# A change to a kernel

A Trainium2 kernel in raw Bass. Each change is traced through the code before it is run; then its result is given, and at the end why.

## The inputs

From the reference program:

~~~python
D_MODEL = 2048
BATCH = 1
SEQ = 256
DEPTH = 1
ATTN_WIDTH = D_MODEL // 2
SSM_WIDTH = D_MODEL - ATTN_WIDTH
HEAD_DIM = 128
N_HEADS = ATTN_WIDTH // HEAD_DIM
ROT_DIM = HEAD_DIM // 4
ROPE_THETA = 500000.0
DILATED_PATTERNS = ((128, 1), (512, 4), (2048, 16))
ATT_BLOCK = 128
SSM_GROUP = 16
N_SSM_GROUPS = SSM_WIDTH // SSM_GROUP
SSM_STATE = 64
DT_MIN = 1e-3
DT_MAX = 1e-1
D_FF = -(-8 * D_MODEL // (3 * 256)) * 256
IN_WIDTH = 3 * ATTN_WIDTH + SSM_WIDTH
RMS_EPS = 1e-6
N_MEM = 256
LRU_WIDTH = D_MODEL
LRU_BLOCKS = 16
LRU_BLOCK_DIM = LRU_WIDTH // LRU_BLOCKS
CONV_WIDTH = 4
LRU_C = 8.0
N_Q_HEADS = 16
N_KV_HEADS = 4
Q_GROUP = N_Q_HEADS // N_KV_HEADS
WINDOW = 128
BLOCK = 128
N_X_HEADS = 4
X_HEAD_DIM = D_MODEL // N_X_HEADS
D_FF_2 = 4 * D_MODEL
N_BRANCH = 3
ROPE_THETA_2 = 10000.0
EPS = 1e-6
SPLITS = (LRU_WIDTH, LRU_WIDTH, N_Q_HEADS * HEAD_DIM, N_KV_HEADS * HEAD_DIM,
          N_KV_HEADS * HEAD_DIM, N_X_HEADS * X_HEAD_DIM, N_BRANCH * D_MODEL)
def setup_inputs(seed=0):
    out = dict(first_inputs(seed))
    for name, value in second_inputs(seed + 1).items():
        if name != "x":
            out[name + "_2"] = value
    return out
def setup_inputs(seed=0):
    import zlib
    import numpy as np
    out = dict(_drawn_inputs(seed))
    spreads = {}
    factors = {'norm1_g': 5.095,
     'a_re': 200.0,
     'log_dt': 2.679,
     'b_re': 12.067,
     'b_im': 12.04,
     'c_re': 11.556,
     'c_im': 12.088,
     'b_glu': 8.0,
     'norm2_g': 2.972,
     'norm_mem_2': 6.925,
     'br_f_2': 200.0,
     'bi_f_2': 190.862,
     'br_b_2': 200.0,
     'bi_b_2': 193.295,
     'attn_sink_2': 176.576,
     'conv_b_2': 8.0,
     'wr_f_2': 4.773,
     'wi_f_2': 2.736,
     'wr_b_2': 4.746,
     'wi_b_2': 2.699,
     'a_im': 3.06,
     'w_br_attn_2': 3.225}
    for name, (base, spread) in spreads.items():
        noise = np.random.default_rng([zlib.crc32(name.encode()), seed]).standard_normal(out[name].shape)
        drawn = base * np.exp(spread * noise) if base else spread * noise
        out[name] = __import__('jax').numpy.asarray(drawn.astype(out[name].dtype))
    for name, factor in factors.items():
        out[name] = (out[name] * factor).astype(out[name].dtype)
    return out
~~~

## The kernel

This version passes the check below. Parts that the changes do not touch are left out, as marked.

~~~python
import math
from contextlib import ExitStack
import numpy as np
import concourse.bass as bass
from concourse import mybir
D = 2048
T = 256
P = 128
KT = D // P
AW = 1024
HD = 128
H1 = AW // HD
# ... lines 13 to 35 left out
class At:
    def __init__(self, reg, k, c):
        self.reg, self.k, self.c = reg, k, c
    def __call__(self, mul=1, add=0):
        c = mul * self.c + add
        if self.reg is None:
# ... lines 42 to 52 left out
def wait(eng, sem, value):
    if not isinstance(value, int) or value > 0:
        eng.wait_ge(sem, value)
def ix(value, n=1):
    return slice(value, value + n) if isinstance(value, int) else bass.ds(value, n)
class Gemm:
    bodies_before = evacs_before = 0
    def __init__(self, w, bodies, unroll=1, blocks=1):
        self.w, self.bodies, self.unroll, self.blocks = w, bodies, unroll, blocks
        self.kt = w.shape[3] // GC
        self.first, self.evacs = Gemm.bodies_before, Gemm.evacs_before
# ... lines 64 to 78 left out
def program(nc, A, out):
# ... lines 80 to 94 left out
    lru_in, lru_gate = Gemm(A["w_lru_in"], 4), Gemm(A["w_lru_gate"], 4)
    in_q2 = Gemm(A["w_in_q2"], 4)
    in_k2, in_v2 = Gemm(A["w_in_k2"], 1), Gemm(A["w_in_v2"], 1)
    in_qm = Gemm(A["w_in_qm"], 4)
# ... lines 99 to 102 left out
    stages += [lru_in, lru_gate, in_q2, in_k2, in_v2, in_qm] + branches + [out2] + [g for pair in ffn2 for g in pair]
    ctx = ExitStack()
    with ctx:
# ... lines 106 to 118 left out
        Q2 = sb("late", [P, 4096])
        WK = sb("work", [P, 4096])
# ... lines 121 to 126 left out
        rms = sb("rms", [P, 2, T])
# ... lines 128 to 137 left out
        def vec(name, a=0, n=None):
            start, size = VEC[name]
            n = size - a if n is None else n
            return vecs[:, start + a:start + a + n] if isinstance(a, int) else vecs[:, bass.ds(a + start, n)]
        def view(buf, at, shape):
            n = int(np.prod(shape))
            v = buf[:, at:at + n]
            return v if len(shape) == 1 else v.rearrange("p (a b) -> p a b", b=shape[1])
        q2, wk = Q2, WK
        fcyc, kcyc, acyc = view(q2, 0, [T]), view(q2, 256, [T]), view(q2, 512, [T])
        sin_t = [view(q2, 768 + 512 * n, [T]) for n in range(2)]
        cos_t = [view(q2, 1024 + 512 * n, [T]) for n in range(2)]
        prod_c, prod_s = view(q2, 1792, [2, T]), view(q2, 2304, [2, T])
        state_g = view(q2, 2816, [2, T])
        state_h = [view(q2, 3328, [2, T]), masks[:, 1, :].rearrange("p (a t) -> p a t", a=2)]
        state_h += [gate_rows[:, n, :].rearrange("p (a t) -> p a t", a=2) for n in range(2)]
        c_stage = view(wk, 2816, [2, P])
        qk_rot, rot_tmp = view(wk, 0, [2, T]), view(wk, 512, [2, T])
        probs, probs_t = view(wk, 1024, [2, T]), view(wk, 1536, [2, T])
        v_stage = view(wk, 2048, [2, P])
        mem_raw = [view(wk, 0, [4, T]), view(wk, 1024, [4, T]), ZP[:, 24:28, :], ZP[:, 28:32, :]]
        b_raw = [view(q2, 0, [PAIRS, 32]), view(q2, 1024, [PAIRS, 32])]
        b_bar = [view(q2, 2048, [PAIRS, 32]), view(q2, 3072, [PAIRS, 32])]
        h_rows = H[:, :, :].rearrange("p a t -> p (a t)").rearrange("p (n d) -> p n d", n=2)
        hg_rows = Q2[:, :].rearrange("p (n d) -> p n d", n=2)
        final_row = ZP[:, KT:KT + UT, :].rearrange("p a t -> p (a t)")
        y_rows = ZP[:, 0:KT, :].rearrange("p a t -> p (a t)").rearrange("p (n d) -> p n d", n=2)
        yg_rows = ZP[:, KT:2 * KT, :].rearrange("p a t -> p (a t)").rearrange("p (n d) -> p n d", n=2)
        post_rows = [view(wk, 0, [D]), view(wk, D, [D])]
# ... lines 167 to 172 stand in the diff
        merged = ZP[:, KT:2 * KT, :].rearrange("p a t -> p (a t)").rearrange("p (n d) -> p n d", n=2)
        q_late = Q2[:, :].rearrange("p (a t) -> p a t", t=T)
        lru_xc = [view(wk, 1792 * n, [T]) for n in range(2)]
        lru_a = [view(wk, 1792 * n + 256, [2, T]) for n in range(2)]
        lru_w = [view(wk, 1792 * n + 768, [2, T]) for n in range(2)]
        lru_i = [view(wk, 1792 * n + 1280, [2, T]) for n in range(2)]
        lru_tmp = [view(wk, 3584, [2, T]), acc[:, :, :]]
        lru_weights = [masks[:, n, :].rearrange("p (m n) -> p m n", m=4) for n in range(2)]
        pos_raw, ang, ang_tmp = wk[:, 0:T], wk[:, 256:512], wk[:, 512:768]
        k2, v2 = view(wk, 0, [4, T]), view(wk, 1024, [2, 4 * P])
        q_rot, scores2 = view(wk, 2048, [T]), view(wk, 2304, [2, T])
        probs2_t, v2_stage = view(wk, 2816, [2, T]), view(wk, 3328, [2, P])
        probs2 = view(wk, 3584, [2, T])
        qm_stage, mk, mv = view(wk, 0, [4, T]), view(wk, 1024, [4, T]), view(wk, 2048, [4, GC])
        m_probs, m_probs_t = view(wk, 3072, [2, T]), view(wk, 3584, [2, T])
        values = ZP[:, 3 * UT:4 * UT, :].rearrange("p a t -> p (a t)").rearrange("p (k c) -> p k c", k=2)
        by_head = ZP[:, :, :].rearrange("p (a b) t -> p b a t", b=H1)
        def heads(h, first, n):
            v = by_head[:, ix(h()), first:first + n, :]
            return v.rearrange("p b a t -> p (b a) t") if n > 1 else v.rearrange("p b a t -> p (b a t)")
        def v_head(h):
            return values[:, :, ix(h(HD), HD)]
# ... lines 195 to 205 left out
        evac = [sem(f"evac{n}") for n in range(2)]
# ... lines 207 to 215 left out
        hi_done, lo_done, mm_done = sem("hi_done"), sem("lo_done"), sem("mm_done")
# ... lines 217 to 233 left out
        u_done, scans_done, dirs_summed, lru_y = sem("u_done"), sem("scans_done"), sem("dirs_summed"), sem("lru_y")
# ... lines 235 to 243 left out
        half_done, scaled, silu_scaled = sem("half_done"), sem("scaled"), sem("silu_scaled")
# ... lines 245 to 252 left out
        def parts_loaded(eng, q, i):
            wait(eng, bu_done, q(4, i - 1))
            step = in_scratch[ix(q()), 32 * i:32 * i + 32]
# ... lines 256 to 260 left out
        def _(sp):
            sp.dma_start(vecs[:, :], A["vecs"]).then_inc(vecs_in, 16)
            first_tile = {in_qk: 0, in_v: 2, mem_k: 3, mem_v: 5}
            def next_parts(g, b, j):
                q, half = b.halved().plus(first_tile[g]), b.c % 2
                if j == 2 and g is in_qk and b() == 0:
# ... lines 267 to 269 left out
                elif j == 1 and not (g is in_qk and b() == 0):
                    parts_loaded(sp, q, 2 * half + 1)
                if j == 5:
                    parts_loaded(sp, q.plus(half), 2 - 2 * half)
            for g in stages:
                if g is mem_k:
                    sp.wait_ge(late_out, 32)
                for b, _ in g.stretches(sp, peel=g in (in_u, in_qk, out_attn)):
                    for j in range(SLOTS):
                        if g is in_u and b() == 0 and j < 4:
                            sp.dma_start(H[:, 4 * j:4 * j + 4, :], A["x"][:, 4 * j:4 * j + 4, :]).then_inc(x_in[j], 16)
                        wait(sp, lo_done, b(SLOTS, SLOTS * g.first + j - RING + 1))
                        sp.dma_start(RAW[:, j % RING:j % RING + 1, 0:g.kt * GC],
                                     g.w[ix(b(2, j // UNITS)), j % UNITS].rearrange("a p n -> p a n"))\
# ... lines 284 to 286 left out
                        if g is out_attn and j % 4 == 2 and 2 * b() + j // 4 < 3:
                            parts_loaded(sp, At(None, 0, 7), 2 * b() + j // 4 + 1)
                        if g in branches and j == 4 and b.c % 2 == 0:
                            wait(sp, evac[1], b(1, g.evacs - 1))
                            sp.dma_start(bias_row[:, :], A["gate_bias_rows"][ix(b.halved()(1, 4 * branches.index(g)))]
# ... lines 292 to 298 left out
        def _(pe):
            def first_of(b):
                return isinstance(b(), int) and b() == 0
            def rows(g, b, j, operands, squared=False, rows_before=False):
# ... lines 303 to 305 left out
                if i == 0 and first_of(block.plus(-(block.c % 2))) and not rows_before:
                    pe.wait_ge(evac[block()], g.evacs)
                elif i == 0:
                    wait(pe, evac[0], block(1, g.evacs - 1))
                    wait(pe, evac[1], block(1, g.evacs - 1))
# ... lines 311 to 326 left out
            def units(g, b, j, operands, tokens_out=False, rows_before=False):
                wait(pe, lo_done, b(SLOTS, SLOTS * g.first + j + 1))
                per = UNITS // g.blocks
                group, i = b.times(g.blocks).plus(j // (2 * per)), j % per
                p = j // per % 2
                if i == 0 and rows_before and j < UNITS:
                    pe.wait_ge(evac[0], g.evacs - 1 + p)
                    pe.wait_ge(evac[1], g.evacs - 1 + p)
                elif i == 0:
                    wait(pe, evac[p], group(1, g.evacs))
                xh, xl, off = operands
                for n in range(2):
                    for k in range(g.kt):
                        kk = off + i * g.kt + k
                        first, end = i == 0 and k == 0, i == per - 1 and k == g.kt - 1
                        o = GP[:, 2 * p + n, 0:T]
                        if tokens_out:
                            cols = slice(k * GC, (k + 1) * GC)
                            wh, wl = HI[:, j % RING, cols], LO[:, j % RING, cols]
                            ah, al = xh[:, kk, n * P:(n + 1) * P], xl[:, kk, n * P:(n + 1) * P]
                            pe.matmul(o, ah, wh, start=first, stop=False)
                            pe.matmul(o, al, wh, start=False, stop=False)
                            mm = pe.matmul(o, ah, wl, start=False, stop=end)
                        else:
                            cols = slice(k * GC + n * P, k * GC + (n + 1) * P)
                            wh, wl = HI[:, j % RING, cols], LO[:, j % RING, cols]
                            pe.matmul(o, wh, xh[:, kk, :], start=first, stop=False)
                            pe.matmul(o, wh, xl[:, kk, :], start=False, stop=False)
                            mm = pe.matmul(o, wl, xh[:, kk, :], start=False, stop=end)
                mm.then_inc(mm_done, 1)
            def unit_pairs(g, b, j, rows_before):
                p = j // UNITS
                wait(pe, lo_done, b(SLOTS, SLOTS * g.first + j + 1))
                if j % UNITS == 0 and rows_before:
                    pe.wait_ge(evac[0], g.evacs - 1 + p)
                    pe.wait_ge(evac[1], g.evacs - 1 + p)
                elif j % UNITS == 0:
                    wait(pe, evac[p], b(1, g.evacs))
                for k in range(g.kt):
                    kk = (j % UNITS) * g.kt + k
                    first, end = j % UNITS == 0 and k == 0, j % UNITS == UNITS - 1 and k == g.kt - 1
                    for n in range(2):
                        cols = slice(k * GC + n * P, k * GC + (n + 1) * P)
                        pe.matmul(GP[:, 2 * p + n, :], HI[:, j % RING, cols], XS[:, kk, :, :].rearrange("p a t -> p (a t)"),
                                  start=first, stop=False)
                    for n in range(2):
                        cols = slice(k * GC + n * P, k * GC + (n + 1) * P)
                        mm = pe.matmul(GP[:, 2 * p + n, 0:T], LO[:, j % RING, cols], XS[:, kk, 0, :], start=False, stop=end)
                mm.then_inc(mm_done, 1)
# ... lines 376 to 391 left out
            def ssm(slot, b, q0):
                q, half = b.halved().plus(q0), b.c % 2
# ... lines 394 to 425 left out
            def rows_spread(n):
                pe.wait_ge(row_diag, n + 1)
                pe.matmul(bank_a[:, 0, :], ones[:, :], rms[:, 1, :], start=True, stop=True).then_inc(row_spread, 1)
# ... lines 429 to 436 left out
            def residual_turned(c, before, source):
                if before:
                    pe.wait_ge(hg_done, c + 1)
                else:
                    pe.wait_ge(evac[0], out_ssm.evacs + c + 1)
                    pe.wait_ge(evac[1], out_ssm.evacs + c + 1)
# ... lines 443 to 454 left out
            for b, _ in in_u.stretches(pe, peel=True):
                for j in range(SLOTS):
# ... lines 457 to 463 left out
                    units(in_u, b, j, x)
            for b, _ in in_qk.stretches(pe, peel=True):
                for j in range(SLOTS):
                    ssm(j, b, 0)
                    units(in_qk, b, j, x)
# ... lines 469 to 473 left out
            for b, _ in mem_k.stretches(pe, peel=True):
                for j in range(SLOTS):
# ... lines 476 to 479 left out
                    units(mem_k, b, j, u, rows_before=first_of(b))
# ... lines 481 to 486 left out
            for b, _ in out_attn.stretches(pe, peel=True):
                for j in range(SLOTS):
# ... lines 489 to 497 left out
                    rows(out_attn, b, j, x, rows_before=True)
            ssm_out(q7)
            for b, _ in glu.stretches(pe, peel=True):
                for j in range(SLOTS):
                    if j < 2:
                        pe.wait_ge(yl_done, (1, 3)[j])
                    units(glu, b, j, (XH, XL, UT), rows_before=True)
# ... lines 505 to 512 left out
            for n, (up, down) in enumerate(ffn1):
                for b, _ in up.stretches(pe, peel=True):
                    for j in range(SLOTS):
                        if n == 0 and first_of(b):
# ... lines 517 to 522 left out
                        unit_pairs(up, b, j, rows_before=first_of(b))
# ... lines 524 to 543 left out
            for b, _ in lru_in.stretches(pe, peel=True):
                for j in range(SLOTS):
                    if first_of(b):
                        if j == 1:
                            residual_turned(3, 4, hg_rows)
                        if j < 4:
# ... lines 550 to 556 stand in the diff
                    lru(j, b, 0)
                    units(lru_gate, b, j, x)
            for b, _ in in_q2.stretches(pe, peel=False):
                for j in range(SLOTS):
                    lru(j, b, 4)
                    units(in_q2, b, j, x)
# ... lines 563 to 572 stand in the diff
                    if slot == 4 * n + 2:
                        wait(pe, rope_done, h(1, H1 + 1))
                        wait(pe, masked, h(1, H1))
                        kv = k2[:, ix(b.halved()()), :].rearrange("p a t -> p (a t)")
                        for t in range(2):
# ... lines 578 to 599 left out
            def memory(slot, b):
                h, half = b.halved(), b.c % 2
                if slot == 6 and half == 0:
# ... lines 603 to 609 left out
                if slot == 3 and half == 1:
# ... lines 611 to 616 left out
                if slot == 5 and half == 1:
# ... lines 618 to 634 left out
            for n, g in enumerate(branches):
                for b, _ in g.stretches(pe, peel=True):
                    for j in range(SLOTS):
# ... lines 638 to 649 left out
                        rows(g, b, j, u if b.c % 2 else x, rows_before=n > 0)
            for b, _ in out2.stretches(pe, peel=True):
                for j in range(SLOTS):
# ... lines 653 to 656 left out
                    rows(out2, b, j, x, squared=True, rows_before=True)
# ... lines 658 to 667 left out
            for n, (up, down) in enumerate(ffn2):
                for b, _ in up.stretches(pe, peel=True):
                    for j in range(SLOTS):
                        if n == 0 and first_of(b):
                            if j == 0:
                                pe.wait_ge(y_sq, 8)
                                pe.wait_ge(evac[1], up.evacs)
# ... lines 675 to 680 left out
                            if j == 7:
                                pe.wait_ge(z_diag, 1)
                                pe.wait_ge(pre_lo, 4)
                                pe.matmul(bank_a[:, 0, :], ones[:, :], rms[:, 1, :], start=True, stop=True).then_inc(z_row, 1)
                        unit_pairs(up, b, j, rows_before=first_of(b))
# ... lines 686 to 699 left out
        def stream(eng, g, split, late, events, tail=None):
            for b, _ in g.stretches(eng, peel=True):
                for j in range(SLOTS):
                    split(g, b, j)
                    if j >= LAG:
                        events(j - LAG, b)
                    elif isinstance(b(), int) and b() == 0:
                        if late:
                            late[0](SLOTS - LAG + j, late[1])
                        if j == LAG - 1 and tail:
                            tail()
                    else:
                        events(SLOTS - LAG + j, b.before())
            return events, At(None, 0, g.bodies - 1)
        @block.scalar
        def _(act):
# ... lines 716 to 720 left out
            def upper(g, b, j):
# ... lines 722 to 733 left out
            def nothing(slot, b):
# ... lines 735 to 769 left out
            def in_u_events(slot, b):
# ... lines 771 to 776 left out
                if slot == 0 and b() == 1:
                    act.wait_ge(evac[1], in_u.evacs + 1)
# ... lines 779 to 827 left out
            def upper_out(h):
                wait(act, pv_done, h(1, 1))
                act.activation(XH[:, ix(h()), :], bank_a[:, 0:1, :], ACT.Copy).then_inc(oh_done, 1)
            def qk_events(slot, b):
                ssm(slot, b, 0)
                if b() == 0 and slot == 0:
                    act.wait_ge(evac[1], in_u.evacs + 2)
# ... lines 835 to 849 left out
            def mem_out(scratch, g, p, b):
                wait(act, evac[p], b(1, g.evacs + 1))
                act.dma_start(scratch[ix(b(2, p))].rearrange("a p k t -> p (a k) t"), mem_stage[p]).then_inc(memkv_out[p], 16)
# ... lines 853 to 890 left out
            def glu_events(slot, b):
                gidx, half = slot // 2, slot // 4
# ... lines 893 to 898 left out
                if slot in (3, 7):
                    act.wait_ge(gated, half + 1)
                    act.activation(UH[:, 4 * half:4 * half + 4, :], ZP[:, UT + 4 * half:UT + 4 * half + 4, :], ACT.Copy)\
                       .then_inc(gh_done, 1)
            late = stream(act, glu, upper, late, glu_events, tail=gelu_y)
# ... lines 904 to 913 left out
            def out_ssm_events(slot, b):
                if slot == 7:
                    for n in range(2):
                        act.wait_ge(evac[n], out_ssm.evacs + b() + 1)
# ... lines 918 to 922 left out
            late = stream(act, out_ssm, upper, late, blocks(out_ssm_events))
            act.wait_ge(ol_done, H1)
            act.dma_start(pos_raw.bitcast(i32), A["positions"]).then_inc(pos_in, 16)
            def half_out(g, b, slot, dst):
                wait(act, mm_done, b(SLOTS, SLOTS * g.first + slot + 1))
                p = slot // 4
                act.activation(dst, GP[:, 2 * p:2 * p + 2, T:2 * T], ACT.Copy).then_inc(half_done, 1)
            def gated_upper(b, first):
                wait(act, act_gated, b(1, first + 1))
                act.activation(UH[:, ix(b(2), 2), :], ZP[:, 6:8, :], ACT.Copy).then_inc(act_hi, 1)
            def up_events(g, first):
                def f(slot, b):
# ... lines 935 to 939 left out
                    if slot in (3, 7):
                        half_out(g, b, slot, ZP[:, 8:10, :])
# ... lines 942 to 951 left out
            def last_down_events(slot, b):
                if slot == 7:
                    for n in range(2):
                        act.wait_ge(evac[n], ffn1[2][1].evacs + b() + 1)
# ... lines 956 to 970 left out
            done = 0
            for n, (up, down) in enumerate(ffn1):
                late = stream(act, up, upper, late, up_events(up, done), tail=last_residual_hi if n == 0 else None)
                late = stream(act, down, upper, late, down_after(up, done, last_down_events if n == 2 else nothing),
                              tail=(second_constants, lru_constants, None)[n])
                done += up.bodies
# ... lines 977 to 988 left out
            def gelu_gate(b):
                wait(act, evac[0], b(1, lru_gate.evacs))
                wait(act, evac[1], b(1, lru_gate.evacs))
                t = gr[:, ix(b(4, -4), 4), :]
                act.activation(t, t, ACT.Gelu_apprx_tanh).then_inc(gr_done, 1)
            def lru(slot, b, before):
                c = b.plus(before)
                if slot == 3:
                    for n in range(2):
                        wait(act, lru_mm, c(2, n + 1))
                        wait(act, scans_done, c(2, n - 1))
# ... lines 1000 to 1004 left out
                if slot == 4:
                    wait(act, lru_y, c(2))
                    for n in range(2):
                        wait(act, sig_gates, c(2, n + 1))
                        for d in range(2):
                            ins = act.activation(lru_w[n][:, d, :], lru_a[n][:, d, :], ACT.Tanh, scale=small[:, 15, ix(c(2, 16 * d + n))])
                    ins.then_inc(gap_done, 1)
                    wait(act, gap_done, c(1, 1))
                    for n in range(2):
                        for d in range(2):
                            ins = act.activation(lru_a[n][:, d, :], lru_a[n][:, d, :], ACT.Exp, scale=small[:, 16, ix(c(2, 16 * d + n))])
# ... lines 1016 to 1025 left out
                if slot == 1 and isinstance(b(), int) and b() == 0:
                    gelu_gate(At(None, 0, 4))
                lru(slot, b, 4)
            def qm_events(slot, b):
                if slot == 5:
# ... lines 1031 to 1043 stand in the diff
                for n in range(2):
                    h = b.times(2).plus(-n)
                    if isinstance(h(), int) and not 0 <= h() < 16:
                        continue
                    if slot == 4 - 4 * n:
# ... lines 1049 to 1057 left out
                    if slot == 7 - 4 * n:
                        wait(act, pv_done, h(1, H1 + 1))
                        act.activation(q_late[:, ix(h()), :], bank_b[:, 0:1, :], ACT.Copy).then_inc(oh_done, 1)
            def v2_head(b, n):
                kv = b.halved() if n == 0 or b.c % 2 else b.plus(-2).halved()
                return v2[:, :, ix(kv(HD), HD)]
            def gates(n, slot, b):
                if slot == 5 and body_before(b, n):
                    (b, n) = body_before(b, n)
                    if b.c % 2 == 0:
                        for t in range(2):
                            wait(act, evac[t], b(1, branches[n].evacs + 1))
                        act.activation(gate_rows[:, :, :], gate_rows[:, :, :], ACT.Sigmoid).then_inc(gate_sig, 1)
            def memory(slot, b):
                h, half = b.halved(), b.c % 2
                if slot == 4 and half == 0:
                    wait(act, scores_done, h(1, HEADS))
                    act.activation(qm_stage[:, :, :], qm[:, ix(h(4), 4), :], ACT.Copy).then_inc(qm_staged, 1)
                if slot == 0 and half == 1:
# ... lines 1077 to 1081 left out
                if slot == 3 and half == 1:
                    wait(act, pt_done, h(1, HEADS + 1))
                    act.activation(m_probs_t[:, :, :], bank_a[:, :, :], ACT.Copy).then_inc(pt_copied, 1)
                if slot == 5 and half == 1:
                    wait(act, pv_done, h(1, HEADS + 1))
                    act.activation(qm[:, ix(h(4, 2), 2), :], bank_y[:, :, :], ACT.Copy)
                    act.activation(qm[:, ix(h(4), 2), :], bank_b[:, :, :], ACT.Copy).then_inc(oh_done, 1)
# ... lines 1089 to 1122 left out
            late = stream(act, branches[0], upper, late, branch_events(0))
            late = stream(act, branches[1], upper, late, branch_events(1), tail=operand(0, q_late, UH))
            late = stream(act, branches[2], upper, late, branch_events(2), tail=operand(1, qm, UH))
            def squares_of(g, source, before):
                def f(slot, b):
                    if g is out2 and slot == 2 and b() == 0:
                        merged_chunk(3)
                    if g is out2 and slot == 5 and b() == 3:
                        act.activation(row_cols[:, 2:3], consts[:, 0:1], ACT.Sqrt, bias=consts[:, 0:1])
                    if slot == 7:
                        for done, n in enumerate((1, 0) if g is out2 else (0, 1)):
                            src = source(b, n)
                            wait(act, y_sq, before + 2 * b() + done)
# ... lines 1136 to 1138 left out
            def in_bank(b, n):
                if n == 1:
                    act.wait_ge(mm_done, SLOTS * (out2.first + b() + 1))
                else:
                    act.wait_ge(evac[0], out2.evacs + b() + 1)
                return GP[:, 2 * (b() % 2) + n, :]
            def in_rows(b, n):
                act.wait_ge(evac[n], ffn2[3][1].evacs + b() + 1)
                return y_rows[:, n, 512 * b():512 * b() + 512]
            late = stream(act, out2, upper, late, squares_of(out2, in_bank, 0))
# ... lines 1149 to 1168 left out
            def squared_upper(b, p, first):
                wait(act, scaled, b(2, done + first + p + 1))
                act.activation(up_square, up_space, ACT.Square).then_inc(up_sq, 1)
                wait(act, up_sq, b(2, first + p + 1))
                act.activation(UH[:, ix(b(4, 2 * p), 2), :], up_square, ACT.Copy).then_inc(up_hi, 1)
# ... lines 1174 to 1197 left out
        def _(dve):
# ... lines 1199 to 1211 left out
            def row(v):
                return v.unsqueeze(1).to_broadcast([P, 2, T])
# ... lines 1214 to 1278 left out
            def input_roots(n):
                dve.wait_ge(in_root, n + 1)
                dst = (rms_col[:, 0, :], row_cols[:, 6:8])[n]
                link(dve.reciprocal(dst, row_cols[:, 4 * n + 2:4 * n + 4]))
                dve.wait_ge(ident_in, 16)
                diagonal(dst).then_inc(row_diag, 1)
            def scaled_out(g, b, slot, dst):
                o = taken(g, b, slot)
                dve.tensor_tensor(dst, o, row(rms[:, 0, :]), ALU.mult).then_inc(evac[slot // 4], 1)
# ... lines 1288 to 1322 left out
            def rotate_in(s, par):
# ... lines 1324 to 1327 left out
                dve.tensor_tensor(prod_s, bank_b[:, :, :], row(sin_t[par]), ALU.mult).then_inc(pq_done, 1)
            def scan_and_rotate_out(s, par):
# ... lines 1330 to 1336 left out
                dve.tensor_tensor(prod_s, state_g, row(sin_t[par]), ALU.mult).then_inc(pq2_done, 1)
# ... lines 1338 to 1354 left out
            def attention(slot, h):
                if slot == 3 and not (isinstance(h(), int) and h() == 0):
                    lower_out(h.before())
                if slot == 1:
# ... lines 1359 to 1363 left out
                    dve.tensor_tensor(qk_rot, qk, row(cos_sin[:, 0, :]), ALU.mult).then_inc(qk_sin, 1)
# ... lines 1365 to 1475 left out
            def glu_events(slot, b):
                if slot in (3, 7):
                    half = slot // 4
                    dve.wait_ge(evac[1], glu.evacs + half + 1)
                    t, y = slice(UT + 4 * half, UT + 4 * half + 4), slice(4 * half, 4 * half + 4)
                    dve.tensor_tensor(ZP[:, t, :], ZP[:, t, :], ZP[:, y, :], ALU.mult).then_inc(gated, 1)
                    dve.wait_ge(gh_done, half + 1)
# ... lines 1483 to 1498 left out
            def halves_added(b, slot, halves, dst, half):
                p = slot // 4
                wait(dve, half_done, b(2, halves + p + 1))
                dve.tensor_tensor(dst, GP[:, 2 * p:2 * p + 2, 0:T], half, ALU.add).then_inc(evac[p], 1)
            def product(g, b, first):
                wait(dve, evac[1], b(1, g.evacs + 1))
                wait(dve, silu_scaled, b(1, first + 1))
                dve.tensor_tensor(ZP[:, 6:8, :], ZP[:, 6:8, :], ZP[:, 4:6, :], ALU.mult).then_inc(act_gated, 1)
            def gated_lower(b, first):
                wait(dve, act_hi, b(1, first + 1))
                dve.tensor_tensor(UL[:, ix(b(2), 2), :], ZP[:, 6:8, :], UH[:, ix(b(2), 2), :].bitcast(f32),
                                  ALU.subtract).then_inc(act_lo, 1)
            def up_events(g, first):
                def f(slot, b):
# ... lines 1513 to 1519 left out
                    if slot in (3, 7):
                        halves_added(b, slot, 2 * first, ZP[:, 2 + slot - 3:4 + slot - 3, :], ZP[:, 8:10, :])
                    if slot == 4:
                        if early:
                            spread_copied(2)
                        wait(dve, evac[0], b(1, g.evacs + 1))
                        dve.tensor_tensor(ZP[:, 2:4, :], ZP[:, 2:4, :], row(rms[:, 0, :]), ALU.mult).then_inc(scaled, 1)
                    if slot == 6:
                        wait(dve, silu_done, b(1, first + 1))
                        dve.tensor_tensor(ZP[:, 4:6, :], ZP[:, 4:6, :], row(rms[:, 0, :]), ALU.mult).then_inc(silu_scaled, 1)
# ... lines 1530 to 1542 left out
            def last_down_events(slot, b):
                if isinstance(b(), int) and b() == 0:
                    last_of_up(slot, ffn1[2][0], ffn1[0][0].bodies + ffn1[1][0].bodies)
                if slot == 7:
# ... lines 1547 to 1550 left out
                    for n in range(2):
                        dve.wait_ge(evac[n], ffn1[2][1].evacs + b() + 1)
# ... lines 1553 to 1587 left out
            done = 0
            for n, (up, down) in enumerate(ffn1):
                late = stream(dve, up, lower, late, up_events(up, done), tail=last_residual_lower if n == 0 else None)
                late = stream(dve, down, lower, late, last_down_events if n == 2 else down_events(up, down, done),
                              tail=(second_constants, lru_constants, None)[n])
                done += up.bodies
            def last_block_lower():
                residual_lower(3, 4, "mix_pre")
            def block_norms(slot):
# ... lines 1597 to 1606 left out
                if slot == 2:
                    dve.wait_ge(mix_root, 1)
                    link(dve.reciprocal(row_cols[:, 6:8], row_cols[:, 6:8]))
                    tt(rms_col[:, 0, :], row_cols[:, 6:8], row_cols[:, 2:4], ALU.mult)
                    diagonal(rms_col[:, 0, :]).then_inc(row_diag, 1)
# ... lines 1612 to 1622 stand in the diff
                    for n in range(2):
                        src = xr[:, ix(c(2, n)), :].rearrange("p a t -> p (a t)")
                        def tap(k):
                            return vec("conv_w", c(2, 16 * k + n), 1)
                        v = lru_xc[n]
# ... lines 1628 to 1641 left out
            def scans(c):
# ... lines 1643 to 1645 left out
                for n in range(2):
                    wait(dve, u_done, c(2, n + 1))
                    dve.tensor_tensor_scan(lru_w[n][:, 0, :], lru_a[n][:, 0, :], lru_i[n][:, 0, :], 0.0, ALU.mult, ALU.add)
                    dve.tensor_tensor_scan(lru_w[n][:, 1, ::-1], lru_a[n][:, 1, ::-1], lru_i[n][:, 1, ::-1], 0.0, ALU.mult, ALU.add)\
                       .then_inc(scans_done, 1)
            def lru_gate_events(slot, b):
                lru(slot, b, 0)
                if slot in (3, 7):
                    scaled_out(lru_gate, b, slot, gr[:, ix(b(4, 2 * (slot // 4)), 2), :])
            def q2_events(slot, b):
                lru(slot, b, 4)
                if slot in (3, 7):
                    scaled_out(in_q2, b, slot, q_late[:, ix(b(4, 2 * (slot // 4)), 2), :])
            def k2_events(slot, b):
                if slot == 0:
                    scans(At(None, 0, 7))
# ... lines 1662 to 1668 stand in the diff
                    dve.tensor_tensor(v2[:, :, GC * p:GC * p + GC], o, col(rms_col[:, 0, :]), ALU.mult).then_inc(evac[p], 1)
            def qm_events(slot, b):
                if slot == 5:
                    wait(dve, lru_hi, b(1, 1))
                    t = ix(b(4), 4)
                    dve.tensor_tensor(UL[:, t, :], gr[:, t, :], UH[:, t, :].bitcast(f32), ALU.subtract).then_inc(lru_lo, 1)
                if slot == 2:
                    wait(dve, evac[1], in_k2.evacs + 1)
                    k, sin = k2[:, ix(b()), :].rearrange("p a t -> p (a t)"), cos_sin[:, 1, :]
                    dve.tensor_tensor(scores2[0:64, 0, :], k[64:128], sin[64:128], ALU.mult)
                    dve.tensor_tensor(scores2[64:128, 0, :], k[0:64], sin[0:64], ALU.mult)
                    dve.tensor_tensor(scores2[:, 1, :], k, cos_sin[:, 0, :], ALU.mult).then_inc(k_cos, 1)
# ... lines 1681 to 1687 stand in the diff
                    if slot == 4 * n:
                        q, sin = q_late[:, ix(h()), :].rearrange("p a t -> p (a t)"), cos_sin[:, 1, :]
                        dve.tensor_tensor(acc[0:64, 0, :], q[64:128], sin[64:128], ALU.mult)
                        dve.tensor_tensor(acc[64:128, 0, :], q[0:64], sin[0:64], ALU.mult)
                        dve.tensor_tensor(q_rot, q, cos_sin[:, 0, :], ALU.mult).then_inc(qk_sin, 1)
# ... lines 1693 to 1718 left out
            def memory(slot, b):
                h, half = b.halved(), b.c % 2
                if slot == 6 and half == 0:
# ... lines 1722 to 1726 left out
                if slot == 1 and half == 1:
# ... lines 1728 to 1731 left out
            def gates(n, slot, b, last=False):
# ... lines 1733 to 1744 left out
                elif slot == (0 if last else 3):
                    wait(dve, gate_sig, c(1, 4 * n + 1))
                    for t in range(2):
                        dst = merged[:, t, ix(c(512), 512)] if n == 0 else gate_rows[:, t, :]
                        dve.tensor_tensor(dst, gate_rows[:, t, :], GP[:, bank + t, :], ALU.mult).then_inc(evac[t], 1)
                if slot == (1 if last else 5) and b.c % 2 and n > 0:
                    for t in range(2):
                        wait(dve, evac[t], b(1, branches[n].evacs + 1))
                    m = merged[:, :, ix(c(512), 512)]
# ... lines 1754 to 1828 left out
            def sum_root():
                dve.wait_ge(z_root, 1)
                link(dve.reciprocal(row_cols[:, 6:8], row_cols[:, 6:8]))
                for n in range(2):
                    ins = dve.tensor_tensor(rms[:, 1, n * P:(n + 1) * P], ident[:, :], row_cols[:, 6 + n:7 + n].to_broadcast([P, P]), ALU.mult)
                ins.then_inc(z_diag, 1)
            def up2_events(g, first):
                def f(slot, b):
                    if slot == 2 and first == 0 and isinstance(b(), int) and b() == 0:
                        sum_root()
                    if slot == 1 and not (isinstance(b(), int) and b() == 0):
                        clipped(g, b.before(), 1)
# ... lines 1841 to 1847 stand in the diff
                    if slot == 5:
                        clipped(g, b, 0)
                    if slot == 7:
                        squared_lower(b, 0, first)
                return f
            def clipped(g, b, p):
                wait(dve, evac[p], b(1, g.evacs + 1))
                dve.scalar_tensor_tensor(up_space, up_space, 0.0, row(rms[:, 0, :]), ALU.max, ALU.mult).then_inc(scaled, 1)
            def squared_lower(b, p, first):
                wait(dve, up_hi, b(2, first + p + 1))
                t = ix(b(4, 2 * p), 2)
                dve.tensor_tensor(UL[:, t, :], up_square, UH[:, t, :].bitcast(f32), ALU.subtract).then_inc(up_lo, 1)
            def down2_events(g, n, up):
                def f(slot, b):
# ... lines 1862 to 1865 left out
                    if slot == 7:
# ... lines 1867 to 1873 left out
                        if n == 3:
                            if b() == 0:
                                dve.wait_ge(z_sq, 2)
                            for t in range(2):
                                dve.wait_ge(evac[t], g.evacs + b() + 1)
# ... lines 1879 to 1881 left out
            late = stream(dve, lru_in, lower, late, lru_in_events, tail=last_block_lower)
            late = stream(dve, lru_gate, lower, late, lru_gate_events)
            late = stream(dve, in_q2, lower, late, q2_events)
            late = stream(dve, in_k2, lower, late, k2_events)
            late = stream(dve, in_v2, lower, late, v2_events)
            late = stream(dve, in_qm, lower, late, qm_events)
# ... lines 1888 to 1890 left out
            late = stream(dve, branches[2], lower, late, branch_events(2), tail=operand(1, qm, UH, UL))
# ... lines 1892 to 1901 left out
        def _(pool):
# ... lines 1903 to 1911 left out
            def cycles(s):
                pool.tensor_tensor(fcyc, steps[:, :], small[:, 6, ix(s())].to_broadcast([P, T]), ALU.mult).then_inc(cyc_half, 1)
                wait(pool, cyc_half, s(1, 1))
                pool.tensor_tensor(kcyc, fcyc, consts[:, 2:3].to_broadcast([P, T]), ALU.add).then_inc(cyc_done, 1)
            def pair(q, i, last=False, last_but_one=False):
# ... lines 1917 to 1921 left out
                if i == 0 and not (isinstance(q(), int) and q() == 0):
                    pool.dma_start(c_stage[:, :, :], A["c_re_im"][ix(q())].rearrange("a p k n -> p (a k) n")).then_inc(cs_in, 16)
# ... lines 1924 to 1946 left out
            def lru(c, gelus, last=False):
# ... lines 1948 to 1950 left out
                if not last:
                    for n in range(2):
                        wait(pool, lru_mm, c(2, n + 1))
                        pool.dma_start(lru_weights[n], A["w_lru_gates"][ix(c(2, 2 + n))].rearrange("a p m n -> p (a m) n"))\
# ... lines 1955 to 1958 left out
                for n in range(2):
                    wait(pool, scans_done, c(2, n + 1))
                    pool.tensor_tensor(lru_w[n][:, 0, :], lru_w[n][:, 0, :], lru_w[n][:, 1, :], ALU.add).then_inc(dirs_summed, 1)
                for n in range(2):
                    wait(pool, dirs_summed, c(2, n + 1))
                    wait(pool, gr_done, gelus)
                    y = gr[:, ix(c(2, n)), :].rearrange("p a t -> p (a t)")
# ... lines 1966 to 2003 left out
def laid_out(i):
# ... lines 2005 to 2047 left out
    for name, (_, n) in VEC.items():
        if name == "sink":
            cols.append(np.broadcast_to(i["attn_sink_2"][0][None, :], (P, n)))
        elif name == "freq":
            half = HD // 2
# ... lines 2053 to 2096 left out
~~~

## The check

Each version is built for the chip and then run in the instruction-level simulator with its race detector on. The run must end, and the outputs must be finite and agree with the reference within bounds. A version can fail by a data race, a semaphore race, a deadlock, NaN or inf, wrong values, a read of memory that it has not written, or a refusal by the build. The simulator fills memory that was never written with NaN and refuses most reads of bytes that still belong to an earlier tile.

## Change 1, to the kernel above

~~~diff
--- before.py
+++ after.py
@@ -167,6 +167,7 @@
         stage_rows = ZP[:, 8:24, :].rearrange("p a t -> p (a t)").rearrange("p (n d) -> p n d", n=2)
         mem_stage = [view(wk, 3072, [2, T]), view(wk, 3584, [2, T])]
         up_space = masks[:, 1, :].rearrange("p (a t) -> p a t", a=2)
+        second_half, qm_half = view(wk, 2048, [2, T]), view(wk, 3072, [2, T])
         up_half, up_square = view(wk, 0, [2, T]), view(wk, 512, [2, T])
         xr, gr = ZP[:, 0:KT, :], ZP[:, KT:2 * KT, :]
         qm = ZP[:, 0:KT, :]
@@ -550,7 +551,7 @@
                             pe.wait_ge(res_lo, 4 + j + 1)
                         if j == 6:
                             root_spread(1)
-                    units(lru_in, b, j, x, rows_before=first_of(b))
+                    unit_pairs(lru_in, b, j, rows_before=first_of(b))
             pe.wait_ge(row_copied, 2)
             for b, _ in lru_gate.stretches(pe, peel=False):
                 for j in range(SLOTS):
@@ -563,10 +564,13 @@
             for g in (in_k2, in_v2):
                 for b, _ in g.stretches(pe, peel=True):
                     for j in range(SLOTS):
-                        units(g, b, j, x, tokens_out=g is in_v2)
+                        if g is in_k2:
+                            unit_pairs(g, b, j, rows_before=False)
+                        else:
+                            units(g, b, j, x, tokens_out=True)
             for b, _ in in_qm.stretches(pe, peel=True):
                 for j in range(SLOTS):
-                    units(in_qm, b, j, x)
+                    unit_pairs(in_qm, b, j, rows_before=False)
             def local(slot, b):
                 for n in range(2):
                     h = b.times(2).plus(n)
@@ -1031,13 +1035,22 @@
                     wait(act, lru_y, 16)
                     t = ix(b(4), 4)
                     act.activation(UH[:, t, :], gr[:, t, :], ACT.Copy).then_inc(lru_hi, 1)
+                if slot in (3, 7):
+                    half_out(in_qm, b, slot, qm_half)
             def lru_in_events(slot, b):
                 if isinstance(b(), int) and b() == 0:
                     block_roots(slot)
+                if slot in (3, 7):
+                    half_out(lru_in, b, slot, second_half)
+            def k2_events(slot, b):
+                if slot == 3:
+                    act.wait_ge(scans_done, 16)
+                if slot in (3, 7):
+                    half_out(in_k2, b, slot, second_half)
             late = stream(act, lru_in, upper, late, lru_in_events, tail=last_block_hi)
             late = stream(act, lru_gate, upper, late, lru_gate_events)
             late = stream(act, in_q2, upper, late, q2_events)
-            late = stream(act, in_k2, upper, late, nothing)
+            late = stream(act, in_k2, upper, late, k2_events)
             late = stream(act, in_v2, upper, late, nothing)
             late = stream(act, in_qm, upper, late, qm_events)
             def local(slot, b):
@@ -1612,11 +1625,15 @@
                 if slot == 3:
                     spread_copied(3)
                     dve.memset(small[:, 23, 5:6], 0.0).then_inc(row_copied, 2)
+            def halves_scaled(g, b, slot, halves, half, dst):
+                halves_added(b, slot, halves, dst, half)
+                wait(dve, evac[slot // 4], b(1, g.evacs + 1))
+                dve.tensor_tensor(dst, dst, row(rms[:, 0, :]), ALU.mult)
             def lru_in_events(slot, b):
                 if isinstance(b(), int) and b() == 0:
                     block_norms(slot)
                 if slot in (3, 7):
-                    scaled_out(lru_in, b, slot, xr[:, ix(b(4, 2 * (slot // 4)), 2), :])
+                    halves_scaled(lru_in, b, slot, 2 * done, second_half, xr[:, ix(b(4, 2 * (slot // 4)), 2), :])
             def lru(slot, b, before):
                 c = b.plus(before)
                 if slot == 0:
@@ -1662,7 +1679,7 @@
                 if slot == 3:
                     dve.wait_ge(lru_y, 16)
                 if slot in (3, 7):
-                    scaled_out(in_k2, b, slot, k2[:, 2 * (slot // 4):2 * (slot // 4) + 2, :])
+                    halves_scaled(in_k2, b, slot, 2 * done + 8, second_half, k2[:, 2 * (slot // 4):2 * (slot // 4) + 2, :])
             def v2_events(slot, b):
                 if slot in (3, 7):
                     o, p = taken(in_v2, b, slot), slot // 4
@@ -1681,7 +1698,7 @@
                     wait(dve, k_cos, b(1, 1))
                     dve.tensor_tensor(k, scores2[:, 0, :], scores2[:, 1, :], ALU.add).then_inc(k_roped, 1)
                 if slot in (3, 7):
-                    scaled_out(in_qm, b, slot, qm[:, ix(b(4, 2 * (slot // 4)), 2), :])
+                    halves_scaled(in_qm, b, slot, 2 * done + 10, qm_half, qm[:, ix(b(4, 2 * (slot // 4)), 2), :])
             def local(slot, b):
                 for n in range(2):
                     h = b.times(2).plus(n)
@@ -1841,7 +1858,7 @@
                     if slot == 3 and not (isinstance(b(), int) and b() == 0):
                         squared_lower(b.before(), 1, first)
                     if slot in (3, 7):
-                        halves_added(b, slot, 2 * done + first, up_space, up_half)
+                        halves_added(b, slot, 2 * done + 18 + first, up_space, up_half)
                     if slot == 4 and first == 0 and isinstance(b(), int) and b() == 0:
                         dve.wait_ge(z_row, 1)
                         link(dve.tensor_copy(rms[:, 0, :], bank_a[:, 0, :]))
~~~

### Trace

1. The diff in order.
- Views: `second_half` is WK columns 2048..2560 and `qm_half` is WK columns 3072..3584. Neither allocates space.
- PE `lru_in`: `units` becomes `unit_pairs`, with `rows_before=first_of(b)` kept.
- PE `in_k2` and `in_qm`: `unit_pairs`, `rows_before=False`. `in_v2` keeps `units`.
- ACT: `half_out` at slots 3 and 7 of `in_qm`, `lru_in` and `in_k2`, each incrementing `half_done`. A new `k2_events` has a `scans_done` 16 wait.
- DVE: new `halves_scaled`, used for `xr`, `k2` and `qm` with bases `2*done`, `2*done+8` and `2*done+10`.
- DVE `up2_events`: base `2*done + 18 + first`.

2. PE arithmetic. `unit_pairs` multiplies HI by `XS[:, kk, :, :]`, 512 columns into `GP[:, 2p+n, :]`, then LO by the high half into `0:T`. One full 2 KiB bank is one legal matmul output. The start flag sits on the first full-width matmul of each bank, so both halves begin cleared; later writes carry `start=False`. Columns 0:T hold wh·xh + wl·xh and T:2T holds wh·xl. Their sum is the three products of `units`. The next stage's `units` begins with `start=first`, which clears the bits of the whole bank, so leftovers in T:2T are harmless.

3. Are both halves of XS ready? In `lru_in` body 0, PE waits `res_lo, 4 + j + 1` before slot j<4, so all 16 k-tiles are covered by slot 3. Later stages reuse the same x.

4. Bank release, `lru_in` body 0. At j=0, p=0, PE waits both `evac` at `g.evacs-1`. At j=4, p=1, it waits both at `g.evacs`, stricter than `units`. Those last `evac` increments belong to the preceding down stage, and `residual_turned(3, 4, ...)` at j=1 already needed `hg_done` 4. No new cycle appears. For later bodies, `evac[p]` at `b(1, g.evacs)` frees the pair before reuse.

5. PSUM collisions. ACT reads T:2T only after `mm_done` reaches slot+1, so the group has finished. DVE reads 0:T of the same banks after `half_done`, so ACT has finished. `evac[p]` fires on the DVE add, after which PE may write. The three engines take turns, as the Trainium skill's PSUM page demands per bank and quadrant.

6. Counts on `half_done`. After ffn1 it holds 2·done. `lru_in` has 4 bodies: body 0 waits 2·done+1 and +2, body 1 +3 and +4, body 3 +7 and +8. `in_k2` waits +9 and +10. `in_qm` runs from +11 to +18. ffn2 body 0 waits 2·done+18+first+1. Since 8+2+8=18, every wait names exactly its own copy. `done` on DVE is final before these streams run, and `squares_of` shadows it only inside an ACT function.

7. Does `evac` now promise too much? `halves_added` increments it at the add, and the multiplication by `rms[:, 0, :]` follows without an increment. The pair itself is safe: DVE waits `b(1, g.evacs + 1)` before reading `dst`. The consumers need looking at.
- `xr`: the convolution reads it on DVE in `lru` slot 0. Body 3 of `lru_in`, tiles 14..15, is scaled in the late part of `lru_gate` and is read only for c=7, in the last `in_q2` body.
- `k2`: the DVE rope at `in_qm` slot 2 waits `evac[1]` at `in_k2.evacs + 1`, which shows only the add. The whole `in_v2` stage lies between. The v2 events need v2 matmuls, whose `lo_done` comes from later DVE splits, and the skill calls the VectorE queue strict FIFO. The scaling is therefore finished.
- `qm`: ACT stages it after `scores_done` at h+HEADS in the branches, which depends on PE and DVE work issued after the last scale.
The early increment reaches no printed reader of unscaled data.

8. `second_half` in `lru_in`. WK 2048..2560 lies inside `post_rows[1]`. PE's slot 1 waits `hg_done` 4, the end of the preceding row work, and ACT writes only after slot 3's `mm_done`. The post-row lines are left out, but the printed order puts the write after that residual. The same bytes are `lru_a[1]`, first written by ACT at `lru` slot 3 after `lru_mm` 2; that needs the DVE convolution, issued after the late slot 7 of `lru_in` body 3.

9. `second_half` in `in_k2`. The last `lru_a[1]` reader is the scan of c=7, n=1, issued at DVE slot 0. Two `scans_done` increments per c over 8 c's make 16, and ACT waits exactly `scans_done` 16. Could that hang? The DVE scan precedes its slot 3 waits and needs `u_done`, fed by earlier work, so ACT gets through. Afterwards `scores2` (2304..2816) is written by DVE in `in_qm`, after its wait for `evac[1]` at `in_k2.evacs + 1`, which shows its own read done.

10. `qm_half`, 3072..3584. It was `lru_i[1]`, whose last read is also covered by `scans_done` 16, passed on ACT earlier. It overlaps `probs2_t` (2816..3328) and `v2_stage` (3328..3584), which belong to local attention in the branches. `k2`, `v2` and `scores2` are disjoint from it. The last DVE read, body 3 slot 7, comes in the late part of branch 0, before DVE's first local rope. `probs2_t` depends on that rope. The `v2_stage` copy is left out; ACT has by then issued several branch splits, tied to PE through the ring.

11. Reuse of one half buffer between slots 3 and 7. `half_out` has no wait on DVE's read. With LAG=2 or 3, DVE issues the slot 3 add after split 5 or 6, before split 7. PE's slot 7 needs `lo_done` 8, so `mm_done` 8 implies the read is over. From slot 7 to the next slot 3: the read is issued after next-body split 1 or 2, before split 3, and next-body `mm_done` slot 3 covers it. LAG and RING are left out. For a race, LAG would have to be 4 or more with a ring too deep for ACT's split to supply the order. The ffn1 and ffn2 uses also have `scaled` waits, so they do not settle this. PE's spread at j=6, consumed at DVE slot 3, needs LAG of at least 2 and fits a small LAG.

12. Legality. ACT reads fp32 PSUM and writes fp32 SBUF. The DVE add has one PSUM tensor, and the scale has only SBUF operands. `half_out`, `halves_added` and `row` are defined earlier in the same engine functions. Copy is in every activation table set, by the skill's ScalarE page.

13. Weighing. Sums, counts and overlaps close. The riskiest access is the ACT overwrite of `second_half` at slot 7, closed by `wait(pe, lo_done, b(SLOTS, SLOTS * g.first + j + 1))` together with a small LAG. Next is the reuse of `lru_a[1]`, closed by `act.wait_ge(scans_done, 16)`. The forecast is a pass, with the unseen LAG as the remaining doubt.

Verdict before the run: it passes the check (chance of passing: 78 in 100).

### Result

The version passed the check. It also gave the right result on a Trainium2 chip.

## Why change 1 passed

A near version failed with a data race:

~~~text
RaceCondition: Single-core race (core 0)
WRITE(work) without proper synchronization with prior op READ(work) which is DVE instruction #1386, but this WRITE is only synchronized with DVE instructions through #1381.
Prior Instruction I-22767 : DVE TensorScalarPtr wait:S[u_done]>=16 out=[dt.float32@work_set+2560:[[4096, 128], [1, 256]]] in=[dt.float32@work_set+2048:[[4096, 128], [1, 256]], 0, dt.float32@work_set+3072:[[4096, 128], [1, 256]]] op0=AluOpType.mult reverse0=False op1=AluOpType.add reverse1=False apply_transpose=False is_tensor_scalar_addr=False is_scalar_tensor_tensor=True is_tensor_tensor_scan=True negate_second_output=False 
[cut]
~~~

From that version to this one (the hunks that bear on the fault; 2 others are left out):

~~~diff
--- before.py
+++ after.py
@@ -168,5 +168,5 @@
         mem_stage = [view(wk, 3072, [2, T]), view(wk, 3584, [2, T])]
         up_space = masks[:, 1, :].rearrange("p (a t) -> p a t", a=2)
-        second_half = view(wk, 2048, [2, T])
+        second_half, qm_half = view(wk, 2048, [2, T]), view(wk, 3072, [2, T])
         up_half, up_square = view(wk, 0, [2, T]), view(wk, 512, [2, T])
         xr, gr = ZP[:, 0:KT, :], ZP[:, KT:2 * KT, :]
@@ -1044,4 +1044,6 @@
                     half_out(lru_in, b, slot, second_half)
             def k2_events(slot, b):
+                if slot == 3:
+                    act.wait_ge(scans_done, 16)
                 if slot in (3, 7):
                     half_out(in_k2, b, slot, second_half)
@@ -1624,6 +1626,6 @@
                     spread_copied(3)
                     dve.memset(small[:, 23, 5:6], 0.0).then_inc(row_copied, 2)
-            def halves_scaled(g, b, slot, halves, dst):
-                halves_added(b, slot, halves, dst, second_half)
+            def halves_scaled(g, b, slot, halves, half, dst):
+                halves_added(b, slot, halves, dst, half)
                 wait(dve, evac[slot // 4], b(1, g.evacs + 1))
                 dve.tensor_tensor(dst, dst, row(rms[:, 0, :]), ALU.mult)
@@ -1678,5 +1680,5 @@
                     dve.wait_ge(lru_y, 16)
                 if slot in (3, 7):
-                    halves_scaled(in_k2, b, slot, 2 * done + 8, k2[:, 2 * (slot // 4):2 * (slot // 4) + 2, :])
+                    halves_scaled(in_k2, b, slot, 2 * done + 8, second_half, k2[:, 2 * (slot // 4):2 * (slot // 4) + 2, :])
             def v2_events(slot, b):
                 if slot in (3, 7):
@@ -1697,5 +1699,5 @@
                     dve.tensor_tensor(k, scores2[:, 0, :], scores2[:, 1, :], ALU.add).then_inc(k_roped, 1)
                 if slot in (3, 7):
-                    halves_scaled(in_qm, b, slot, 2 * done + 10, qm[:, ix(b(4, 2 * (slot // 4)), 2), :])
+                    halves_scaled(in_qm, b, slot, 2 * done + 10, qm_half, qm[:, ix(b(4, 2 * (slot // 4)), 2), :])
             def local(slot, b):
                 for n in range(2):
~~~

The weakest place is the reuse of `lru_a[1]`. It is WK columns 2048 to 2560 (1792 + 256 = 2048), exactly `second_half`. The last reads there are the two scans of c=7, n=1, issued by `scans(At(None, 0, 7))` at DVE slot 0 of `k2_events`. At slot 3, the `mm_done` on which `half_out` waits says nothing about those scans. `act.wait_ge(scans_done, 16)` does: each c adds two increments, eight c's give 16, and the last increment sits on the reverse scan, issued after the forward one.

The near version lacked that wait. Its message names the unordered DVE read: input `work_set+2048`, output `work_set+2560` (`lru_w[1]`), `wait:S[u_done]>=16`, which is `c(2, n + 1)` for c=7, n=1. The writer was synchronized with DVE only through #1381, while the read is #1386. The writer's text is cut; likely it is the `in_k2` `half_out` at slot 3. The rule comes from the message: a write needs synchronization with the earlier read.

The near version also kept `second_half` for `in_qm`, where `scores2` (2304 to 2816) and `q_rot` (2048 to 2304) overlap it. `qm_half` at 3072 avoids both; that conflict alone was not run. It reuses `lru_i[1]`, whose last read the same wait covers.

The trace in hindsight. Step 9 decided it: it named the c=7, n=1 scan, counted 16 and checked that ACT's wait cannot hang. Step 10 extended this to `qm_half`. Step 10 leaves out overlaps: `m_probs` is also columns 3072 to 3584, used later by memory attention, and `mem_stage[0]` and `post_rows[1]` cover those columns too. Step 8 rested on left-out post-row lines, step 10 on the left-out `v2_stage` copy, and step 11 on the unseen LAG and RING. The pass settles that the checker found no race in these three places in this build; it does not give the value of LAG. The separate chip run gave the right result.

To carry over. When a new staging copy on one engine reuses columns of a scratch buffer, list every view over those columns and find the wait that orders the copy after the last read by another engine; a wait on the copy's own matmul does not by itself cover that read, though it does where that matmul waited for a later compute instruction of the reading engine, as in step 11.
